# Rebalancing engine work in the expert loop and the final combine: down-weight loads, the second expert's low-part split, and the residual add

A Trainium2 kernel in raw Bass, reviewed for correctness before it was run.

## The reference

~~~python
import jax, jax.numpy as jnp
from jax import lax
import numpy as np
D_MODEL = 1024
BATCH = 1
SEQ = 128
DEPTH = 1
DEC_BATCH = 1
DEC_SEQ = 512
PAST_LEN = 128
GRID_W = 64
HEAD_DIM = 64
N_HEADS = D_MODEL // 128
N_KV_HEADS = N_HEADS // 4
KV_GROUP = N_HEADS // N_KV_HEADS
ATTN_CH = N_HEADS * HEAD_DIM
KV_CH = N_KV_HEADS * HEAD_DIM
CONV_CH = D_MODEL // 2
CONV_WIDTH = 31
POOL_WINDOWS = (2, 4, 8, 16)
POOL_GROUPS = 4
POOL_CH = D_MODEL // 2
POOL_GROUP_CH = POOL_CH // POOL_GROUPS
FOURIER_HEADS = 4
FOURIER_CH = D_MODEL // 2
FOURIER_HEAD_CH = FOURIER_CH // FOURIER_HEADS
MIX_WIDTH = ATTN_CH + CONV_CH + POOL_CH + FOURIER_CH
IN_COLS = ATTN_CH + 2 * KV_CH + 2 * CONV_CH + POOL_CH + FOURIER_CH
N_EXPERT_GROUPS = 4
EXPERTS_PER_GROUP = 4
N_EXPERTS = N_EXPERT_GROUPS * EXPERTS_PER_GROUP
TOP_K_IN_GROUP = 2
EXPERT_FF = D_MODEL // 4
ROPE_THETA = 10000.0
ROPE_PAIRS_PER_AXIS = HEAD_DIM // 4
Q_BLOCK = 128
EPS = 1e-6
N_MOD = 6
kernel_name = 'hybrid_flow_prefix_trunk_step'
def rms_norm(x, g):
    xf = x.astype(jnp.float32)
    y = xf * lax.rsqrt(jnp.mean(xf * xf, axis=-1, keepdims=True) + EPS)
    return (y * g.astype(jnp.float32)).astype(x.dtype)
def grid_rope(n_tokens):
    rows = n_tokens // GRID_W
    row = jnp.repeat(jnp.arange(rows), GRID_W).astype(jnp.float32)
    col = jnp.tile(jnp.arange(GRID_W), rows).astype(jnp.float32)
    inv = ROPE_THETA ** (-jnp.arange(ROPE_PAIRS_PER_AXIS, dtype=jnp.float32) / ROPE_PAIRS_PER_AXIS)
    ang = jnp.concatenate([row[:, None] * inv, col[:, None] * inv], axis=-1)
    return jnp.cos(ang)[:, None, :], jnp.sin(ang)[:, None, :]
def apply_rope(x, cos, sin):
    xf = x.astype(jnp.float32).reshape(*x.shape[:-1], HEAD_DIM // 2, 2)
    x0, x1 = xf[..., 0], xf[..., 1]
    out = jnp.stack([x0 * cos - x1 * sin, x0 * sin + x1 * cos], axis=-1)
    return out.reshape(x.shape).astype(x.dtype)
def gqa_attention(q, k, v):
    B, Lq = q.shape[0], q.shape[1]
    nb = Lq // Q_BLOCK
    qb = q.reshape(B, nb, Q_BLOCK, N_KV_HEADS, KV_GROUP, HEAD_DIM).transpose(1, 0, 2, 3, 4, 5)
    scale = HEAD_DIM ** -0.5
    def block(qblk):
        s = jnp.einsum('bqkgd,bskd->bkgqs', qblk, k).astype(jnp.float32) * scale
        p = jax.nn.softmax(s, axis=-1).astype(v.dtype)
        return jnp.einsum('bkgqs,bskd->bqkgd', p, v)
    o = lax.map(block, qb)
    return o.transpose(1, 0, 2, 3, 4, 5).reshape(B, Lq, ATTN_CH)
def conformer_conv(u2, w, b, ln_g, ln_b):
    a, gate = jnp.split(u2, 2, axis=-1)
    u = a * jax.nn.sigmoid(gate)
    y = lax.conv_general_dilated(u, w[:, None, :].astype(u.dtype), window_strides=(1,),
                                 padding=[(CONV_WIDTH // 2, CONV_WIDTH // 2)],
                                 dimension_numbers=('NWC', 'WIO', 'NWC'),
                                 feature_group_count=CONV_CH)
    yf = y.astype(jnp.float32) + b.astype(jnp.float32)
    mu = jnp.mean(yf, axis=-1, keepdims=True)
    var = jnp.mean(jnp.square(yf - mu), axis=-1, keepdims=True)
    yn = (yf - mu) * lax.rsqrt(var + EPS) * ln_g.astype(jnp.float32) + ln_b.astype(jnp.float32)
    return jax.nn.silu(yn).astype(u.dtype)
def multi_scale_pool(u, pool_w, pool_scale):
    B, L, _ = u.shape
    ug = u.reshape(B, L, POOL_GROUPS, POOL_GROUP_CH).astype(jnp.float32)
    cs = jnp.cumsum(ug, axis=1)
    cs = jnp.concatenate([jnp.zeros_like(cs[:, :1]), cs], axis=1)
    t = jnp.arange(L)
    outs = []
    for g, w in enumerate(POOL_WINDOWS):
        lo = jnp.clip(t - w // 2, 0, L)
        hi = jnp.clip(t + w - w // 2, 0, L)
        win_sum = cs[:, hi, g] - cs[:, lo, g]
        mean = win_sum / (hi - lo).astype(jnp.float32)[None, :, None]
        outs.append(mean - ug[:, :, g])
    pooled = jnp.stack(outs, axis=2).astype(u.dtype)
    mixed = jnp.einsum('blgc,gcd->blgd', pooled, pool_w)
    return mixed.reshape(B, L, POOL_CH) * pool_scale
def fourier_mix(u):
    B, L, _ = u.shape
    uh = u.reshape(B, L, FOURIER_HEADS, FOURIER_HEAD_CH).astype(jnp.float32)
    f = jnp.fft.fftn(uh, axes=(1, 3), norm='ortho').real
    return f.reshape(B, L, FOURIER_CH).astype(u.dtype)
def parallel_mixer(h, l, p, ctx_k, ctx_v, rope):
    B, L, _ = h.shape
    proj = h @ p['w_in'][l]
    o1 = ATTN_CH
    o2 = o1 + KV_CH
    o3 = o2 + KV_CH
    o4 = o3 + 2 * CONV_CH
    o5 = o4 + POOL_CH
    q, k, v, conv_in, pool_in, four_in = jnp.split(proj, [o1, o2, o3, o4, o5], axis=-1)
    q = rms_norm(q.reshape(B, L, N_HEADS, HEAD_DIM), p['q_norm'][l])
    k = rms_norm(k.reshape(B, L, N_KV_HEADS, HEAD_DIM), p['k_norm'][l])
    v = v.reshape(B, L, N_KV_HEADS, HEAD_DIM)
    if rope is None:
        keys, vals = k, v
    else:
        cos, sin = rope
        q = apply_rope(q, cos, sin)
        k_lat = apply_rope(k, cos, sin)
        keys = jnp.concatenate([ctx_k.astype(k.dtype), k_lat], axis=1)
        vals = jnp.concatenate([ctx_v.astype(v.dtype), v], axis=1)
    attn = gqa_attention(q, keys, vals)
    conv = conformer_conv(conv_in, p['conv_w'][l], p['conv_b'][l], p['conv_ln_g'][l], p['conv_ln_b'][l])
    pool = multi_scale_pool(pool_in, p['pool_w'][l], p['pool_scale'][l])
    four = fourier_mix(four_in)
    out = jnp.concatenate([attn, conv, pool, four], axis=-1) @ p['w_out'][l]
    return out, k, v
def hier_moe(h, l, p):
    B, L, D = h.shape
    T = B * L
    x = h.reshape(T, D)
    g_logits = (x @ p['router_group_w'][l] + p['router_group_b'][l]).astype(jnp.float32)
    g_prob = jax.nn.softmax(g_logits, axis=-1)
    g_idx = jnp.argmax(g_logits, axis=-1)
    g_w = jnp.take_along_axis(g_prob, g_idx[:, None], axis=-1)
    e_logits = (x @ p['router_expert_w'][l] + p['router_expert_b'][l]).astype(jnp.float32)
    e_logits = e_logits.reshape(T, N_EXPERT_GROUPS, EXPERTS_PER_GROUP)
    e_in = jnp.take_along_axis(e_logits, g_idx[:, None, None], axis=1)[:, 0]
    top_v, top_i = lax.top_k(e_in, TOP_K_IN_GROUP)
    top_p = jax.nn.softmax(top_v, axis=-1)
    local = jnp.sum(jax.nn.one_hot(top_i, EXPERTS_PER_GROUP, dtype=jnp.float32) * top_p[..., None], axis=1)
    gates = (jax.nn.one_hot(g_idx, N_EXPERT_GROUPS, dtype=jnp.float32)[:, :, None] * local[:, None, :])
    gates = gates.reshape(T, N_EXPERTS) * g_w
    hid = jax.nn.silu(jnp.einsum('td,edf->tef', x, p['moe_w_gate'][l])) * jnp.einsum('td,edf->tef', x, p['moe_w_up'][l])
    out = jnp.einsum('tef,efd->td', hid * gates[:, :, None].astype(hid.dtype), p['moe_w_down'][l])
    return out.reshape(B, L, D)
def trunk(x, cond, p, ctx_k_all, ctx_v_all, rope):
    ks, vs = [], []
    for l in range(DEPTH):
        mod = (jax.nn.silu(cond) @ p['w_ada'][l] + p['b_ada'][l])[:, None, :]
        sh1, sc1, g1, sh2, sc2, g2 = jnp.split(mod, N_MOD, axis=-1)
        hmix = rms_norm(x, p['norm_mix'][l]) * (1 + sc1) + sh1
        ctx_k = None if ctx_k_all is None else ctx_k_all[:, l]
        ctx_v = None if ctx_v_all is None else ctx_v_all[:, l]
        mix, k, v = parallel_mixer(hmix, l, p, ctx_k, ctx_v, rope)
        x = x + g1 * mix
        hffn = rms_norm(x, p['norm_ffn'][l]) * (1 + sc2) + sh2
        x = x + g2 * hier_moe(hffn, l, p)
        ks.append(k)
        vs.append(v)
    return rms_norm(x, p['final_norm']), ks, vs
def setup_inputs(seed: int = 0) -> dict:
    key = jax.random.key(seed)
    ks = jax.random.split(key, 32)
    f32 = jnp.float32
    D = D_MODEL
    def nrm(k, shape, scale):
        return jax.random.normal(k, shape, f32) * scale
    kv_shape = (DEC_BATCH, DEPTH, PAST_LEN, N_KV_HEADS, HEAD_DIM)
    return {
        'x_prompt': nrm(ks[0], (BATCH, SEQ, D), 1.0),
        'x_sample': nrm(ks[1], (DEC_BATCH, DEC_SEQ, D), 1.0),
        'cache_k': nrm(ks[2], kv_shape, 1.0),
        'cache_v': nrm(ks[3], kv_shape, 1.0),
        'c': nrm(ks[4], (DEC_BATCH, D), 1.0),
        'c_ctx': nrm(ks[5], (D,), 1.0),
        'w_ada': nrm(ks[6], (DEPTH, D, N_MOD * D), 0.5 * D ** -0.5),
        'b_ada': nrm(ks[7], (DEPTH, N_MOD * D), 0.02),
        'norm_mix': 1.0 + nrm(ks[8], (DEPTH, D), 0.02),
        'norm_ffn': 1.0 + nrm(ks[9], (DEPTH, D), 0.02),
        'w_in': nrm(ks[10], (DEPTH, D, IN_COLS), D ** -0.5),
        'w_out': nrm(ks[11], (DEPTH, MIX_WIDTH, D), MIX_WIDTH ** -0.5),
        'q_norm': 1.0 + nrm(ks[12], (DEPTH, HEAD_DIM), 0.02),
        'k_norm': 1.0 + nrm(ks[13], (DEPTH, HEAD_DIM), 0.02),
        'conv_w': nrm(ks[14], (DEPTH, CONV_WIDTH, CONV_CH), CONV_WIDTH ** -0.5),
        'conv_b': nrm(ks[15], (DEPTH, CONV_CH), 0.02),
        'conv_ln_g': 1.0 + nrm(ks[16], (DEPTH, CONV_CH), 0.02),
        'conv_ln_b': nrm(ks[17], (DEPTH, CONV_CH), 0.02),
        'pool_w': nrm(ks[18], (DEPTH, POOL_GROUPS, POOL_GROUP_CH, POOL_GROUP_CH), POOL_GROUP_CH ** -0.5),
        'pool_scale': 1.0 + nrm(ks[19], (DEPTH, POOL_CH), 0.1),
        'router_group_w': nrm(ks[20], (DEPTH, D, N_EXPERT_GROUPS), D ** -0.5),
        'router_group_b': nrm(ks[21], (DEPTH, N_EXPERT_GROUPS), 0.01),
        'router_expert_w': nrm(ks[22], (DEPTH, D, N_EXPERTS), D ** -0.5),
        'router_expert_b': nrm(ks[23], (DEPTH, N_EXPERTS), 0.01),
        'moe_w_gate': nrm(ks[24], (DEPTH, N_EXPERTS, D, EXPERT_FF), D ** -0.5),
        'moe_w_up': nrm(ks[25], (DEPTH, N_EXPERTS, D, EXPERT_FF), D ** -0.5),
        'moe_w_down': nrm(ks[26], (DEPTH, N_EXPERTS, EXPERT_FF, D), EXPERT_FF ** -0.5),
        'final_norm': 1.0 + nrm(ks[27], (D,), 0.02),
    }
def reference(x_prompt, x_sample, cache_k, cache_v, c, c_ctx, w_ada, b_ada, norm_mix, norm_ffn,
              w_in, w_out, q_norm, k_norm, conv_w, conv_b, conv_ln_g, conv_ln_b, pool_w, pool_scale,
              router_group_w, router_group_b, router_expert_w, router_expert_b,
              moe_w_gate, moe_w_up, moe_w_down, final_norm):
    p = {
        'w_ada': w_ada, 'b_ada': b_ada, 'norm_mix': norm_mix, 'norm_ffn': norm_ffn,
        'w_in': w_in, 'w_out': w_out, 'q_norm': q_norm, 'k_norm': k_norm,
        'conv_w': conv_w, 'conv_b': conv_b, 'conv_ln_g': conv_ln_g, 'conv_ln_b': conv_ln_b,
        'pool_w': pool_w, 'pool_scale': pool_scale,
        'router_group_w': router_group_w, 'router_group_b': router_group_b,
        'router_expert_w': router_expert_w, 'router_expert_b': router_expert_b,
        'moe_w_gate': moe_w_gate, 'moe_w_up': moe_w_up, 'moe_w_down': moe_w_down,
        'final_norm': final_norm,
    }
    y_prompt, ctx_ks, ctx_vs = trunk(x_prompt, c_ctx[None, :], p, None, None, None)
    new_cache_k = jnp.stack(ctx_ks, axis=1)
    new_cache_v = jnp.stack(ctx_vs, axis=1)
    rope = grid_rope(x_sample.shape[1])
    y_sample, _, _ = trunk(x_sample, c, p, cache_k, cache_v, rope)
    return (y_prompt, y_sample, new_cache_k, new_cache_v)
_drawn_inputs = setup_inputs
def setup_inputs(seed=0):
    import zlib
    import numpy as np
    out = dict(_drawn_inputs(seed))
    spreads = {}
    factors = {'cache_k': 8.0,
     'cache_v': 8.0,
     'norm_mix': 3.064,
     'norm_ffn': 4.735,
     'q_norm': 8.0,
     'k_norm': 2.81,
     'conv_b': 8.0,
     'conv_ln_g': 8.0,
     'conv_ln_b': 8.0,
     'pool_scale': 3.589,
     'router_group_b': 8.0,
     'router_expert_b': 21.829,
     'final_norm': 9.56}
    for name, (base, spread) in spreads.items():
        noise = np.random.default_rng([zlib.crc32(name.encode()), seed]).standard_normal(out[name].shape)
        drawn = base * np.exp(spread * noise) if base else spread * noise
        out[name] = __import__('jax').numpy.asarray(drawn.astype(out[name].dtype))
    for name, factor in factors.items():
        out[name] = (out[name] * factor).astype(out[name].dtype)
    return out
~~~

## The kernel before

This version passed the check below.

Parts that the change does not touch are left out, as marked.

~~~python
from contextlib import ExitStack
import numpy as np
import concourse.bass as bass
from concourse import mybir
P = 128
D = 1024
KB = D // P
N_LAT, N_CTX = 512, 128
TOK = N_LAT + N_CTX
TT = TOK // P
LT = N_LAT // P
HEADS, KV, HD = 8, 2, 64
GRP = HEADS // KV
QKV = (HEADS + 2 * KV) * HD
TAPS = 31
HALF = TAPS // 2
CU = HALF + N_LAT + HALF + N_CTX + HALF
CY = N_LAT + HALF + N_CTX
WINDOWS = (2, 4, 8, 16)
PPAD = 8
PU = PPAD + N_LAT + PPAD + N_CTX + PPAD
NE, EPG, NG, FF = 16, 4, 4, 256
CH = 256
CHUNK = KB * CH
NRAW = 4
EPS = 1e-6
ADA1 = 2 * D // CH
ADA2 = 4 * D // CH
W_IN = [(0, KB, n, CH) for n in (768, 1280, 1024, 1536, 1792, 2048)]
W_IN += [(k, 4, n, 512) for n in (0, 2304) for k in (0, 4)] + [(0, KB, 512, CH)]
N_WIN = len(W_IN)
N_CHAN = 6
ROW_C, ROW_NMIX, ROW_NFFN, ROW_FIN, ROW_BADA, ROW_CB, ROW_LG, ROW_LB, ROW_PS = 0, 16, 24, 32, 40, 88, 92, 96, 100
N_ROWS = 104
C_ID, C_DCH, C_DPR, C_EDGE, N_CST = 0, 128, 384, 640, 768
R_U, R_TID, R_E, R_IOTA, N_RT = 0, 128, 136, 152, 168
N_OV = 10
NTILE = NE + N_OV
def build(nc, x_prompt, x_sample, cache_k, cache_v, c, c_ctx, w_ada, b_ada, norm_mix, norm_ffn, w_in, w_out,
# ... lines 40 to 44 left out
    ALU, ACT, AX = mybir.AluOpType, mybir.ActivationFunctionType, mybir.AxisListType
    MUL, ADD, SUB = ALU.mult, ALU.add, ALU.subtract
    ZERO_SLOT = (ADA1 + N_WIN + ADA2 + 3) % NRAW
    RAW = 16512
    HL = RAW + 32768
    XT = HL + 32768
    R1 = XT + 20480
    R2 = R1 + 40960
    L = R2 + 40960
    SM = L + 40960
# ... lines 55 to 165 left out
    gates, slots = small("gates", [2, TT]), small("slots", [2, TT], i32)
    idx, tile_e = small("idx", [NTILE], i32), small("tile_e", [NTILE + 2], i32)
    idxc = [small(f"idxc{q}", [1], i32) for q in range(2)]
    npi, zero_i, ahead = small("npi", [1], i32), small("zero_i", [NTILE], i32), small("ahead", [8], i32)
    assert place[0] <= 229344, place[0]
    ctx = ExitStack()
    PS = ctx.enter_context(nc.psum_tensor("ps", [P, 4096], f32))
# ... lines 173 to 176 left out
    def sem(name):
        return ctx.enter_context(nc.semaphore(name))
    def sems(names):
        return [sem(n) for n in names.split()]
    x_in = [sem(f"x_in{t}") for t in range(TT)]
    raw_in = [sem(f"raw_in{s}") for s in range(NRAW)]
    cst_in, rows_in, tabs_in, dft_in, poolw_in, cache_in, out_sent, zlist_in, tiles_in, g1_in, rt_in, arow_in = sems(
        "cst_in rows_in tabs_in dft_in poolw_in cache_in out_sent zlist_in tiles_in g1_in rt_in arow_in")
    dve_chain, pool_chain = sems("dve_chain pool_chain")
    ones_set, rowsT, vec_made, cond_made, sq_made, var_made, rs_raw, xs_made, xT_ps, xn_made = sems(
        "ones_set rowsT vec_made cond_made sq_made var_made rs_raw xs_made xT_ps xn_made")
    ada_used, a1_made, a1T_ps, gain_made, hf_made, hhi_made, hlo_made = sems(
        "ada_used a1_made a1T_ps gain_made hf_made hhi_made hlo_made")
    hi_made, lo_made, win_used, pads_set, unit_ps, unit_out, glu_made, conv_made = sems(
        "hi_made lo_made win_used pads_set unit_ps unit_out glu_made conv_made")
    qk_var, qk_rsraw, qk_made, pooled_made, arow_fin, rows_sent = sems(
        "qk_var qk_rsraw qk_made pooled_made arow_fin rows_sent")
    sums_ps, mean_read, csq_made, fpq_ps, fpq_made, lnv_made, ln_raw, ln_app, silu_z, cmix_hi, cmix_lo = sems(
        "sums_ps mean_read csq_made fpq_ps fpq_made lnv_made ln_raw ln_app silu_z cmix_hi cmix_lo")
    pm_ps, pm_hi, pm_lo, fm_ps, fm_hi, fm_lo = sems("pm_ps pm_hi pm_lo fm_ps fm_hi fm_lo")
    khi_made, klo_made, vs_hi, vs_lo, kT_ps, kT_made = sems("khi_made klo_made vs_hi vs_lo kT_ps kT_made")
    qs_hi, qs_lo, qT_ps, qT_made, s_ps, nb_made, p_made, rd_made, diag_made, t_ps, pt_hi, pt_lo = sems(
        "qs_hi qs_lo qT_ps qT_made s_ps nb_made p_made rd_made diag_made t_ps pt_hi pt_lo")
    pv_ps, av_made, am_hi, am_lo, am_chain = sems("pv_ps av_made am_hi am_lo am_chain")
    wo_hi, wo_lo, wo_used, mo_ps, x2_made = sems(
        "wo_hi wo_lo wo_used mo_ps x2_made")
    h2_made, h2T_ps, h2T_made, lgT_ps, lgT_made, lg_ps = sems("h2_made h2T_ps h2T_made lgT_ps lgT_made lg_ps")
    h2_sent = [sem(f"h2_sent{s}") for s in range(2)]
    gsub_made, gexp_made, A_made, rank_ps, slots_made, list_sent, idx_in, np_made, first_lo = sems(
        "gsub_made gexp_made A_made rank_ps slots_made list_sent idx_in np_made first_lo")
    m_in = [sem(f"m_in{n}") for n in range(6)]
    xg_in = [sem(f"xg_in{q}") for q in range(2)]
    y_sent = [sem(f"y_sent{q}") for q in range(2)]
    g_hi, g_lo, u_hi, u_lo, dh_made, dl_made, xt_ps, xt_hi, xt_lo, gu_ps, sg_made, hid_made, ht_ps, ht_hi, ht_lo, dn_ps, ys_a, ys_b, idxc_made = sems(
        "g_hi g_lo u_hi u_lo dh_made dl_made xt_ps xt_hi xt_lo gu_ps sg_made hid_made ht_ps ht_hi ht_lo dn_ps ys_a ys_b idxc_made")
    ya_in = [sem(f"ya_in{t}") for t in range(TT)]
    yo_sent = [sem(f"yo_sent{s}") for s in range(2)]
    ya_scaled, x3_made, yo_made = sems("ya_scaled x3_made yo_made")
    wa = w_ada[0].rearrange("(k p) n -> p k n", p=P)
    wi = w_in[0].rearrange("(k p) n -> p k n", p=P)
    wo = w_out[0].rearrange("(k p) n -> p k n", p=P)
    w_g = moe_w_gate[0].rearrange("e (k p) n -> p e k n", p=P)
    w_u = moe_w_up[0].rearrange("e (k p) n -> p e k n", p=P)
    w_d = moe_w_down[0].rearrange("e (f p) n -> p e f n", p=P)
    y_slots = y_rows.rearrange("(p s) n -> p s n", s=NTILE)
    A2_FIRST = ADA1 + N_WIN
    WO_FIRST = A2_FIRST + ADA2
    N_WO = 8
    N_ROUND = ADA2 // NRAW
    def raw_count(n):
        return n % NRAW, 16 * (n // NRAW + 1)
    def wait_raw(eng, n):
        s, v = raw_count(n)
        eng.wait_ge(raw_in[s], v)
        return raw[s]
    UNIT_BANK = [2 * (u % 3) for u in range(2 * N_CHAN)] + [0, 1, 2, 3, 4] + [5, 6, 7, 0, 1] + [2, 3, 4, 5, 6]
    N_UNITS = len(UNIT_BANK)
    UNIT_WAIT = [max(u - 2, 0) for u in range(2 * N_CHAN)] + [10, 10, 11, 11, 12] + [12, 12, 12, 13, 14] + [15, 16, 17, 18, 19]
    def mixrow(k):
        return mix1[:, k] if k < 8 else mix2[:, 4 + k - 8] if k < 12 else mix2[:, k - 12]
    block = ctx.enter_context(nc.Block())
    @block.sync
    def _(sp):
        def chunk(n, src, k):
            s = n % NRAW
            sp.dma_start(raw[s][:, :].rearrange("p (k n) -> p k n", k=k), src).then_inc(raw_in[s], 16)
        def load_weights(e, q, m):
            src = (w_g, w_u, w_d)[m][:, bass.ds(e, 1), :, :].rearrange("p a k n -> p (a k) n")
            sp.dma_start(m_raw[3 * q + m][:, :].rearrange("p (k n) -> p k n", k=KB if m < 2 else 2), src).then_inc(m_in[3 * q + m], 16)
        sp.wait_ge(rows_in, 16 * 11)
        for n in range(A2_FIRST + NRAW):
            if n == 2:
                for t in range(TT):
                    sp.dma_start(x[:, t, :], x_sample[0, t * P:(t + 1) * P, :] if t < LT else x_prompt[0]).then_inc(x_in[t], 16)
            if NRAW <= n < ADA1 + NRAW:
                sp.wait_ge(ada_used, n - NRAW + 1)
            elif n >= ADA1 + NRAW:
                sp.wait_ge(lo_made, n - NRAW - ADA1 + 1)
            if n < ADA1:
                chunk(n, wa[:, :, n * CH:(n + 1) * CH], KB)
            elif n < A2_FIRST:
                k, nk, col, cols = W_IN[n - ADA1]
                chunk(n, wi[:, k:k + nk, col:col + cols], nk)
            else:
                a = n - A2_FIRST + ADA1
                chunk(n, wa[:, :, a * CH:(a + 1) * CH], KB)
# ... lines 263 to 267 left out
        with sp.Fori(1, ADA2 // NRAW) as r:
            for s in range(NRAW):
                sp.wait_ge(ada_used, r * NRAW + (ADA1 - NRAW + s + 1))
                chunk(A2_FIRST + s, wa[:, :, bass.ds(r * (NRAW * CH) + (ADA1 + s) * CH, CH)], KB)
        sp.wait_ge(qk_made, 1)
        sp.dma_start(new_k[0, 0].rearrange("s h d -> s (h d)"), qkv[:, LT, 512:640]).then_inc(out_sent, 16)
# ... lines 274 to 287 left out
        row = mod_rows.rearrange("c (v n) -> c v n", v=4)
        for cnd in range(2):
            sp.dma_start(g1t[:, cnd, :], row[cnd, 0].partition_broadcast(P)).then_inc(g1_in, 16)
        for cnd in range(2):
            sp.dma_start(sh2t[:, cnd, :], row[cnd, 1].partition_broadcast(P)).then_inc(tiles_in, 16)
            sp.dma_start(gain2t[:, cnd, :], row[cnd, 2].partition_broadcast(P)).then_inc(tiles_in, 16)
            sp.dma_start(g2t[:, cnd, :], row[cnd, 3].partition_broadcast(P)).then_inc(tiles_in, 16)
        sp.dma_start(fint[:, :], final_norm.partition_broadcast(P)).then_inc(tiles_in, 16)
        sp.dma_start(wr[:, :, 0:4], router_group_w[0].rearrange("(k p) n -> p k n", p=P)).then_inc(rt_in, 16)
        sp.dma_start(wr[:, :, 4:20], router_expert_w[0].rearrange("(k p) n -> p k n", p=P)).then_inc(rt_in, 16)
        sp.dma_start(rt[:, :], rt_d).then_inc(rt_in, 16)
        sp.dma_start(rbias[:, 0:4], router_group_b[0].partition_broadcast(P)).then_inc(rt_in, 16)
        sp.dma_start(rbias[:, 4:20], router_expert_b[0].partition_broadcast(P)).then_inc(rt_in, 16)
        for i in range(NRAW, N_WO):
            sp.wait_ge(wo_lo, i - NRAW + 1)
            n, cc = i // 4, i % 4
            chunk(WO_FIRST + i, wo[:, 4 * cc:4 * cc + 4, n * 512:(n + 1) * 512], 4)
        for t in range(TT):
            sp.wait_ge(h2_made, t + 1)
            sp.dma_start(h2_rows[t * P:(t + 1) * P, :], h2k[t][:, :]).then_inc(h2_sent[t % 2], 16)
            if t == 0:
                for m in range(3):
                    load_weights(0, 0, m)
        sp.wait_ge(lgT_ps, TT)
        for s in range(2):
            sp.wait_ge(h2_sent[s], 16 * ((TT - s + 1) // 2))
        for m in range(3):
            load_weights(1, 1, m)
        sp.wait_ge(first_lo, 1)
        load_weights(2, 0, 0)
        sp.wait_ge(np_made, 1)
        sp.wait_ge(first_lo, 4)
        last = sp.value_load(npi[0:1, 0:1], min_val=NE // 2 - 1, max_val=(NE + 8) // 2)
        def expert(i):
            return sp.value_load(tile_e[0:1, bass.ds(i, 1)], min_val=0, max_val=NE - 1)
        with sp.Fori(0, last) as r:
            for q in range(2):
                e2, e3 = expert(r * 2 + (q + 2)), expert(r * 2 + (q + 3))
                sp.wait_ge(u_lo, r * 2 + (q + 1))
                load_weights(e2, q, 1)
                sp.wait_ge(g_lo, r * 2 + (q + 2))
                load_weights(e3, 1 - q, 0)
                sp.wait_ge(dl_made, r * 2 + (q + 1))
                load_weights(e2, q, 2)
        for s in range(2):
            sp.wait_ge(y_sent[s], last * 16 + 32)
        for t in range(TT):
            sp.wait_ge(yo_made, t + 1)
            sp.dma_start(y_sample[0, t * P:(t + 1) * P, :] if t < LT else y_prompt[0], yo[t % 2][:, :]).then_inc(yo_sent[t % 2], 16)
        for s in range(2):
            sp.wait_ge(yo_sent[s], 16 * ((TT - s + 1) // 2))
        sp.wait_ge(rows_sent, 16)
        sp.wait_ge(list_sent, 160)
        sp.wait_ge(zlist_in, 32)
        sp.wait_ge(out_sent, 32)
    @block.tensor
    def _(pe):
# ... lines 345 to 378 left out
        unit = 0
        for j, (k0, nk, _, cols) in enumerate(W_IN):
            pe.wait_ge(lo_made, j + 1)
            hi = w_hi[j % 2][:, :].rearrange("p (k n) -> p k n", k=nk)
            lo = w_lo[j % 2][:, :].rearrange("p (k n) -> p k n", k=nk)
            ends = k0 + nk == KB
            for v in range(2 if j < N_CHAN else TT):
                u = unit + v
                if UNIT_WAIT[u] and k0 == 0:
# ... lines 388 to 453 left out
        for h in range(4):
            pe.wait_ge(pm_lo, min(h + 2, 4)) if h < 3 else pe.wait_ge(fm_lo, 1)
            out = pair((2 + h) % 3)
            for a, b in ((0, N_LAT), (N_LAT, TOK)):
# ... lines 458 to 553 left out
        used = AA[:, :, :, :].rearrange("p t g e -> p (t g e)")
        pe.matmul(bank(1, 0, TT * NE), rt[:, R_U:R_U + P], used, start=True, stop=True)
        pe.matmul(bank(1, 128, 128 + TT * NE), ones[:, :], used, start=True, stop=True).then_inc(rank_ps, 1)
        def tokens(r, q):
            pe.wait_ge(xg_in[q], r * 16 + 16)
# ... lines 559 to 561 left out
        def head(i, r_next, q, more):
            pe.wait_ge(u_lo, i + 1)
            pe.wait_ge(xt_lo, i + 1)
            for k in range(KB):
# ... lines 566 to 573 left out
        def tail(i, q):
            pe.wait_ge(ht_lo, i + 1)
            pe.wait_ge(dl_made, i + 1)
            pe.wait_ge(ys_a, i + 1)
            pe.wait_ge(ys_b, i + 1)
            for f in range(2):
                for n in range(2):
                    half = slice(n * 512, (n + 1) * 512)
                    mm = split_mm(bank(6 + n), ht_h[q][:, f, :], ht_l[q][:, f, :], d_hi[:, f, half], d_lo[:, f, half], f == 0, f == 1)
            mm.then_inc(dn_ps, 1)
        pe.wait_ge(np_made, 1)
        last = pe.value_load(npi[0:1, 0:1], min_val=NE // 2 - 1, max_val=(NE + 8) // 2)
        tokens(0, 0)
        pe.wait_ge(first_lo, 4)
        head(0, 0, 0, True)
        with pe.Fori(0, last) as r:
            head(r * 2 + 1, r + 1, 1, True)
            tail(r * 2, 0)
            head(r * 2 + 2, r + 1, 0, True)
            tail(r * 2 + 1, 1)
        head(last * 2 + 1, None, 1, False)
        tail(last * 2, 0)
        tail(last * 2 + 1, 1)
    @block.scalar
    def _(act):
        act.dma_start(cst[:, :], cst_d).then_inc(cst_in, 16)
        for row, src in ((ROW_C, c.rearrange("a (r p) -> (a r) p", p=P)),
                         (ROW_C + 8, c_ctx.rearrange("(r p) -> r p", p=P)),
                         (ROW_NMIX, norm_mix.rearrange("a (r p) -> (a r) p", p=P)),
# ... lines 603 to 608 left out
                         (ROW_PS, pool_scale.rearrange("a (r p) -> (a r) p", p=P))):
            act.dma_start(rows1[row:row + src.shape[0], :], src).then_inc(rows_in, 16)
        act.dma_start(rows2[0:4 * TAPS, :], conv_w[0].rearrange("w (r p) -> (w r) p", p=P)).then_inc(rows_in, 16)
        act.wait_ge(vec_made, 1)
# ... lines 613 to 631 left out
        UNITS_AT = [2, 4, 6, 8, 10, 12, 12, 17, 17, 22, 27]
        def split_hi(j):
            act.wait_ge(raw_in[(ADA1 + j) % NRAW], raw_count(ADA1 + j)[1])
            if j >= 2:
                if W_IN[j - 2][0] + W_IN[j - 2][1] < KB:
                    act.wait_ge(win_used, 1 if j - 2 < 8 else 2)
                else:
                    act.wait_ge(unit_ps, UNITS_AT[j - 2])
            act.activation(w_hi[j % 2][:, :], raw[(ADA1 + j) % NRAW][:, :], ACT.Copy).then_inc(hi_made, 1)
        act.wait_ge(gain_made, 1)
        for k in range(KB):
# ... lines 643 to 645 left out
            for cnd, (a, b) in enumerate(((0, N_LAT), (N_LAT, TOK))):
                act.activation(hf[k % 2][:, a:b], xn[:, k, a:b], ACT.Identity, bias=mods[:, k, cnd:cnd + 1],
                               scale=gain1[:, k, cnd:cnd + 1]).then_inc(hf_made, 1)
            act.wait_ge(hf_made, 2 * k + 2)
            act.activation(hT[:, k, 0, :], hf[k % 2][:, :], ACT.Copy).then_inc(hhi_made, 1)
# ... lines 651 to 655 left out
        for h in range(HEADS + KV):
            src = q_norm if h < HEADS else k_norm
            act.dma_start(qk_gain[:, h * HD:(h + 1) * HD], src[0].partition_broadcast(P)).then_inc(tabs_in, 16)
        act.wait_ge(pads_set, 2)
        unit = 0
# ... lines 661 to 741 left out
        def queries_hi(t):
            act.activation(qs[:, :, 0, :], qkv[:, bass.ds(t, 1), 0:512].rearrange("p a (h d) -> p (a h) d", h=HEADS), ACT.Copy).then_inc(qs_hi, 1)
        def queries_out(t):
            act.wait_ge(qT_ps, t + 1)
# ... lines 746 to 799 left out
        def gate_up_hi(q, count, u):
            act.wait_ge(m_in[3 * q + u], count)
            act.activation(gu_hi[q][:, :, u * FF:(u + 1) * FF], m_raw[3 * q + u][:, :].rearrange("p (k n) -> p k n", k=KB),
                           ACT.Copy).then_inc((g_hi, u_hi)[u], 1)
        def down_hi(q, count):
            act.wait_ge(m_in[3 * q + 2], count)
            act.activation(d_hi[:, :, :].rearrange("p f n -> p (f n)"), m_raw[3 * q + 2][:, :], ACT.Copy).then_inc(dh_made, 1)
        def logits_out(t):
            act.wait_ge(lgT_ps, t + 1)
# ... lines 809 to 836 left out
        def tail(i, r, q, next_down):
            act.wait_ge(dn_ps, i + 1)
            act.wait_ge(y_sent[q], r * 16 + 16)
            act.activation(ys[q][:, 0:512], bank(6), ACT.Copy).then_inc(ys_a, 1)
            if next_down:
                down_hi(1 - q, r * 16 + 16 + 16 * q)
            act.wait_ge(ys_a, i + 2)
            act.wait_ge(ys_b, i + 2)
            act.dma_start(y_slots[:, bass.ds(i, 1), :].rearrange("p a n -> p (a n)"), ys[q][:, :]).then_inc(y_sent[q], 16)
        act.wait_ge(np_made, 1)
        last = act.value_load(npi[0:1, 0:1], min_val=NE // 2 - 1, max_val=(NE + 8) // 2)
        tokens_hi(0, 0)
        head(0, 0, True)
        gate_up_hi(0, 32, 0)
        with act.Fori(0, last) as r:
            for q in range(2):
                gate_up_hi(q, r * 16 + 32, 1)
                head(r * 2 + (q + 1), 1 - q, True)
                gate_up_hi(1 - q, r * 16 + 32 + 16 * q, 0)
                tail(r * 2 + q, r, q, True)
        head(last * 2 + 1, 1, False)
        tail(last * 2, last, 0, True)
        tail(last * 2 + 1, last, 1, False)
        def scale_first(t):
            act.wait_ge(ya_in[t], 32)
            act.activation(ya[t][:, :], ya[t][:, :], ACT.Copy, scale=gates[:, 0, t:t + 1]).then_inc(ya_scaled, 1)
        scale_first(0)
        for t in range(TT):
            if t + 1 < TT:
                scale_first(t + 1)
            act.wait_ge(x3_made, t + 1)
            if t >= 2:
                act.wait_ge(sq_made, 2 * TT + t - 1)
            act.activation(ysq[t % 2][:, :], x[:, t, :], ACT.Square, accum_out=ss[:, t:t + 1]).then_inc(sq_made, 1)
            act.wait_ge(var_made, 3 + t)
            act.activation(rs_x[:, t:t + 1], var_x[:, t:t + 1], ACT.Sqrt).then_inc(rs_raw, 1)
    @block.gpsimd
    def _(pool):
        def link(ins, n=[0]):
            ins.then_inc(pool_chain, 1)
            n[0] += 1
            pool.wait_ge(pool_chain, n[0])
        for n, (s, v) in enumerate(((y_sent[0], 16), (y_sent[1], 16), (ys_a, 1), (ys_b, 1), (g_lo, 2), (u_lo, 2))):
            pool.memset(ahead[:, n:n + 1], 0).then_inc(s, v)
        pool.memset(ones[:, :], 1.0).then_inc(ones_set, 1)
        link(pool.memset(zero_i[:, :], 0))
        pool.dma_start(slot_list.rearrange("(p s) a -> p (s a)", p=P), zero_i[:, :]).then_inc(zlist_in, 16)
        def split_lo(j):
            pool.wait_ge(hi_made, j + 1)
            pool.tensor_tensor(w_lo[j % 2][:, :], raw[(ADA1 + j) % NRAW][:, :], w_hi[j % 2][:, :].bitcast(f32), SUB).then_inc(lo_made, 1)
        split_lo(0)
        pool.wait_ge(hlo_made, KB)
        pool.memset(cu[:, :, :], 0.0).then_inc(pads_set, 1)
        pool.memset(pool_u[:, :, :], 0.0).then_inc(pads_set, 1)
        for j in range(1, N_WIN):
            split_lo(j)
        for g, w in enumerate(WINDOWS):
            pool.wait_ge(unit_out, 8 + g + 1)
            src, have, a, b, s = pool_u[:, g, :], 1, 0, PU, 0
            while have < w:
                dst = pool_t[s][:, :]
                if have == 1:
                    a, b = 1, PU
                    link(pool.tensor_tensor(dst[:, a:b], src[:, a - 1:b - 1], src[:, a:b], ADD))
                else:
                    h = have // 2
                    a, b = a + h, b - h
                    link(pool.tensor_tensor(dst[:, a:b], src[:, a - h:b - h], src[:, a + h:b + h], ADD))
                src, have, s = dst, have * 2, 1 - s
            assert a <= PPAD and b >= PU - PPAD
            for q, (e, left) in enumerate(((PPAD, True), (PPAD + N_LAT, False), (2 * PPAD + N_LAT, True), (2 * PPAD + TOK, False))):
                n = w // 2
                e0 = e if left else e - n
                col = C_EDGE + (g * 4 + q) * 8
                link(pool.tensor_tensor(src[:, e0:e0 + n], src[:, e0:e0 + n], cst[:, col:col + n], MUL))
            mid = slice(PPAD, PU - PPAD)
            link(pool.tensor_scalar(src[:, mid], src[:, mid], 1.0 / w, None, MUL))
            ins = pool.tensor_tensor(pool_u[:, g, mid], src[:, mid], pool_u[:, g, mid], SUB)
            if g < 3:
                link(ins)
        ins.then_inc(pooled_made, 1)
        pool.wait_ge(ada_used, ADA1 + ADA2)
        link(pool.memset(zeros[:, :], 0.0))
        pool.dma_start(y_slots[:, NE:NTILE, :], zeros[:, :].unsqueeze(1).broadcast_to([P, N_OV, D])).then_inc(zlist_in, 16)
        pool.wait_ge(am_lo, 2 * TT)
        for i in range(N_WO):
            pool.wait_ge(wo_hi, i + 1)
            pool.tensor_tensor(w_lo[i % 2][:, :], raw[(WO_FIRST + i) % NRAW][:, :], w_hi[i % 2][:, :].bitcast(f32), SUB).then_inc(wo_lo, 1)
        def gate_up_lo(q, n, u):
            pool.wait_ge((g_hi, u_hi)[u], n + 1)
            cols = slice(u * FF, (u + 1) * FF)
            pool.tensor_tensor(gu_lo[q][:, :, cols], m_raw[3 * q + u][:, :].rearrange("p (k n) -> p k n", k=KB),
                               gu_hi[q][:, :, cols].bitcast(f32), SUB).then_inc(first_lo, 1)
        def down_lo(q):
            pool.tensor_tensor(d_lo[:, :, :].rearrange("p f n -> p (f n)"), m_raw[3 * q + 2][:, :],
                               d_hi[:, :, :].rearrange("p f n -> p (f n)").bitcast(f32), SUB).then_inc(dl_made, 1)
        def gather(q):
            pool.indirect_dma_start(xg[q][:, :], None, h2_rows, bass.IndirectOffsetOnAxis(ap=idxc[q][:, 0:1], axis=0)).then_inc(xg_in[q], 16)
        gate_up_lo(0, 0, 0)
        gate_up_lo(0, 0, 1)
        pool.wait_ge(rt_in, 80)
        link(pool.tensor_copy(tid[:, :], rt[:, R_TID:R_TID + TT]))
        pool.wait_ge(zlist_in, 16)
        pool.wait_ge(slots_made, 1)
        for a in range(2):
            for t in range(TT):
                pool.indirect_dma_start(slot_list, bass.IndirectOffsetOnAxis(ap=slots[:, a, t:t + 1], axis=0), tid[:, t:t + 1], None).then_inc(list_sent, 16)
        pool.wait_ge(list_sent, 160)
        pool.dma_start(idx[:, :], slot_list.rearrange("(p s) a -> p (s a)", p=P)).then_inc(idx_in, 16)
        pool.wait_ge(idx_in, 16)
        for s in range(2):
            pool.wait_ge(h2_sent[s], 16 * ((TT - s + 1) // 2))
        for q in range(2):
            pool.tensor_copy(idxc[q][:, :], idx[:, q:q + 1]).then_inc(idxc_made, 1)
            pool.wait_ge(idxc_made, q + 1)
            gather(q)
        gate_up_lo(1, 1, 0)
        gate_up_lo(1, 1, 1)
        pool.wait_ge(np_made, 1)
        last = pool.value_load(npi[0:1, 0:1], min_val=NE // 2 - 1, max_val=(NE + 8) // 2)
        def look_up(i, q):
            pool.wait_ge(xt_ps, i - 1)
            pool.tensor_tensor(ahead[:, 6:7], zero_i[:, 0:1], zero_i[:, 0:1], ADD)
            pool.tensor_copy(idxc[q][:, :], idx[:, bass.ds(i, 1)]).then_inc(idxc_made, 1)
            pool.wait_ge(idxc_made, i + 1)
            pool.tensor_tensor(ahead[:, 7:8], zero_i[:, 0:1], zero_i[:, 0:1], ADD)
            gather(q)
        with pool.Fori(0, last) as r:
            for q in range(2):
                look_up(r * 2 + (q + 2), q)
                pool.wait_ge(dh_made, r * 2 + (q + 1))
                down_lo(q)
        for q in range(2):
            pool.wait_ge(dh_made, last * 2 + (q + 1))
            down_lo(q)
        for s in range(2):
            pool.wait_ge(y_sent[s], last * 16 + 32)
        pool.tensor_tensor(idxc[0][:, :], idx[:, 0:1], idx[:, 0:1], ADD).then_inc(idxc_made, 1)
        for t in range(TT):
            for a, y in ((0, ya), (1, yb)):
                pool.indirect_dma_start(y[t][:, :], None, y_rows, bass.IndirectOffsetOnAxis(ap=slots[:, a, t:t + 1], axis=0)).then_inc(ya_in[t], 16)
    @block.vector
    def _(dve):
        def link(ins, n=[0]):
            ins.then_inc(dve_chain, 1)
            n[0] += 1
            dve.wait_ge(dve_chain, n[0])
        def refine(y, v, tmp):
            link(dve.reciprocal(y, y))
            link(dve.tensor_tensor(tmp, y, y, MUL))
            link(dve.tensor_tensor(tmp, tmp, v, MUL))
            link(dve.tensor_scalar(tmp, tmp, -0.5, 1.5, MUL, ADD))
            link(dve.tensor_tensor(y, y, tmp, MUL))
        dve.wait_ge(rowsT, 1)
# ... lines 991 to 1160 left out
        for t in range(TT):
            cnd = 0 if t < LT else 1
            link(dve.scalar_tensor_tensor(out=h2k[t][:, :], in0=x[:, t, :], scalar=rs_x[:, t:t + 1], in1=gain2t[:, cnd, :], op0=MUL, op1=MUL))
            dve.tensor_tensor(h2k[t][:, :], h2k[t][:, :], sh2t[:, cnd, :], ADD).then_inc(h2_made, 1)
        def first_of(dst, flags):
            link(dve.tensor_copy(seen[:, :, :], flags[:, :, 0:1]))
# ... lines 1167 to 1221 left out
        ov_incl = cum[0][:, 8:24]
        link(dve.tensor_scalar(ovf[:, :], rt[:, R_IOTA:R_IOTA + N_OV], ov_incl[:, NE - 1:NE], None, ALU.is_lt))
        link(dve.tensor_reduce(npf[:, :], ovf[:, :].rearrange("p (o a) -> p a o", a=2)[:, 0:1, :], AX.X, ADD))
        link(dve.tensor_scalar(npf[:, :], npf[:, :], NE / 2 - 1.0, None, ADD))
        dve.tensor_copy(npi[:, :], npf[:, :])
        link(dve.tensor_tensor(ovt[:, :, :], ov_incl.unsqueeze(1).broadcast_to([P, N_OV, NE]),
                               rt[:, R_IOTA:R_IOTA + N_OV].unsqueeze(2).broadcast_to([P, N_OV, NE]), ALU.is_le))
        link(dve.tensor_reduce(ovf[:, :], ovt[:, :, :], AX.X, ADD))
        link(dve.tensor_scalar(ovf[:, :], ovf[:, :], float(NE - 1), None, ALU.min))
        dve.tensor_copy(tile_e[:, NE:NTILE], ovf[:, :])
        dve.memset(tile_e[:, NTILE:NTILE + 2], 0)
        dve.tensor_copy(tile_e[:, 0:NE], rt[:, R_E:R_E + NE]).then_inc(np_made, 1)
        link(dve.tensor_scalar(fl[:, :, :], rank[:, :, :], float(P), None, ALU.is_ge))
        for m in range(2, TT):
            link(dve.scalar_tensor_tensor(out=fl[:, :, :], in0=rank[:, :, :], scalar=float(m * P), in1=fl[:, :, :], op0=ALU.is_ge, op1=ADD))
        link(dve.tensor_tensor(c1[:, :], ov_incl, n_ov[:, :], SUB))
        link(dve.tensor_tensor(c1[:, :], c1[:, :], rt[:, R_E:R_E + NE], SUB))
        link(dve.tensor_scalar(c1[:, :], c1[:, :], float(NE - 1), None, ADD))
        link(dve.tensor_scalar(smap[:, :, :], fl[:, :, :], 1.0, None, ALU.is_ge))
        link(dve.tensor_tensor(smap[:, :, :], smap[:, :, :], c1[:, :].unsqueeze(1).broadcast_to([P, TT, NE]), MUL))
        link(dve.scalar_tensor_tensor(out=smap[:, :, :], in0=fl[:, :, :], scalar=1.0 - P * NTILE, in1=smap[:, :, :], op0=MUL, op1=ADD))
        link(dve.scalar_tensor_tensor(out=smap[:, :, :], in0=rank[:, :, :], scalar=float(NTILE), in1=smap[:, :, :], op0=MUL, op1=ADD))
        link(dve.tensor_tensor(smap[:, :, :], smap[:, :, :], rt[:, R_E:R_E + NE].unsqueeze(1).broadcast_to([P, TT, NE]), ADD))
        for a, A in enumerate((A1, A2)):
            flat = A[:, :, :, :].rearrange("p t g e -> p t (g e)")
            link(dve.tensor_tensor(flat, flat, smap[:, :, :], MUL))
            link(dve.tensor_reduce(posf[:, a, :], flat, AX.X, ADD))
        dve.tensor_copy(slots[:, :, :], posf[:, :, :]).then_inc(slots_made, 1)
        def gate_up_lo(q, n, u):
            dve.wait_ge((g_hi, u_hi)[u], n + 1)
            cols = slice(u * FF, (u + 1) * FF)
            dve.tensor_tensor(gu_lo[q][:, :, cols], m_raw[3 * q + u][:, :].rearrange("p (k n) -> p k n", k=KB),
                              gu_hi[q][:, :, cols].bitcast(f32), SUB).then_inc((g_lo, u_lo)[u], 1)
        def tokens_lo(n, q):
            dve.wait_ge(xt_hi, n + 1)
# ... lines 1257 to 1260 left out
            dve.tensor_tensor(hid[:, :], sg[:, :], bank(2 + q, FF, 2 * FF), MUL).then_inc(hid_made, 1)
            if more:
                tokens_lo(i + 1, 1 - q)
            dve.wait_ge(ht_hi, i + 1)
            dve.tensor_tensor(ht_l[q][:, :, :].rearrange("p f n -> p (f n)"), bank(4, 0, FF),
                              ht_h[q][:, :, :].rearrange("p f n -> p (f n)").bitcast(f32), SUB).then_inc(ht_lo, 1)
        def tail(i, r, q):
            dve.wait_ge(dn_ps, i + 1)
            dve.wait_ge(y_sent[q], r * 16 + 16)
            dve.tensor_copy(ys[q][:, 512:D], bank(7)).then_inc(ys_b, 1)
        dve.wait_ge(np_made, 1)
        last = dve.value_load(npi[0:1, 0:1], min_val=NE // 2 - 1, max_val=(NE + 8) // 2)
        tokens_lo(0, 0)
        head(0, 0, True)
        gate_up_lo(0, 2, 0)
        with dve.Fori(0, last) as r:
            for q in range(2):
                gate_up_lo(q, r * 2 + (q + 2), 1)
                head(r * 2 + (q + 1), 1 - q, True)
                gate_up_lo(1 - q, r * 2 + (q + 3), 0)
                tail(r * 2 + q, r, q)
        head(last * 2 + 1, 1, False)
        tail(last * 2, last, 0)
        tail(last * 2 + 1, last, 1)
        def combine(t):
            cnd = 0 if t < LT else 1
            dve.wait_ge(ya_scaled, t + 1)
            link(dve.scalar_tensor_tensor(out=ya[t][:, :], in0=yb[t][:, :], scalar=gates[:, 1, t:t + 1], in1=ya[t][:, :], op0=MUL, op1=ADD))
            link(dve.tensor_tensor(ya[t][:, :], ya[t][:, :], g2t[:, cnd, :], MUL))
            dve.tensor_tensor(x[:, t, :], x[:, t, :], ya[t][:, :], ADD).then_inc(x3_made, 1)
        def finish(t):
            col = slice(t, t + 1)
            dve.wait_ge(sq_made, 2 * TT + t + 1)
            dve.tensor_scalar(var_x[:, col], ss[:, col], 1.0 / D, EPS, MUL, ADD).then_inc(var_made, 1)
            dve.wait_ge(rs_raw, 3 + t)
            refine(rs_x[:, col], var_x[:, col], nw[:, col])
            if t >= 2:
                dve.wait_ge(yo_sent[t % 2], 16 * (t // 2))
            dve.scalar_tensor_tensor(out=yo[t % 2][:, :], in0=x[:, t, :], scalar=rs_x[:, col], in1=fint[:, :], op0=MUL, op1=MUL).then_inc(yo_made, 1)
        combine(0)
        for t in range(TT):
            if t + 1 < TT:
                combine(t + 1)
            finish(t)
    ctx.close()
def constants():
    p = np.arange(P)
    cst = np.zeros((P, N_CST), np.float32)
    cst[:, C_ID:C_ID + P] = np.eye(P)
    ang = 2 * np.pi * np.outer(p, p) / P
    cst[:, C_DCH:C_DCH + P] = np.cos(ang)
    cst[:, C_DCH + P:C_DCH + 2 * P] = -np.sin(ang)
    cst[:, C_DPR:C_DPR + P] = np.cos(ang) / P
    cst[:, C_DPR + P:C_DPR + 2 * P] = np.sin(ang) / P
    for g, w in enumerate(WINDOWS):
        n = w // 2
        for q in range(4):
            length = N_LAT if q < 2 else N_CTX
            for i in range(n):
                t = i if q % 2 == 0 else length - n + i
                cnt = min(t + w - n, length) - max(t - n, 0)
                cst[:, C_EDGE + (g * 4 + q) * 8 + i] = w / cnt
    rt = np.zeros((P, N_RT), np.float32)
    rt[:, R_U:R_U + P] = p[:, None] < p[None, :]
    rt[:, R_TID:R_TID + TT] = p[:, None] + P * np.arange(TT)
    rt[:, R_E:R_E + NE] = np.arange(NE)
    rt[:, R_IOTA:R_IOTA + N_OV] = np.arange(N_OV)
    n = np.arange(N_LAT)
# ... lines 1329 to 1335 left out
_INS = ['x_prompt', 'x_sample', 'cache_k', 'cache_v', 'c', 'c_ctx', 'w_ada', 'b_ada', 'norm_mix', 'norm_ffn', 'w_in',
# ... lines 1337 to 1339 left out
_OUTS = [(1, N_CTX, D), (1, N_LAT, D), (1, 1, N_CTX, KV, HD), (1, 1, N_CTX, KV, HD)]
def kernel(**inputs):
# ... lines 1342 to 1346 left out
    for name, a in [(n, inputs[n]) for n in _INS] + list(tables.items()):
        a = np.ascontiguousarray(a)
        arrays[f"in_{name}_dram"] = a
        args.append(nc.dram_tensor(f"in_{name}_dram", a.shape, mybir.dt.from_np(a.dtype), kind="ExternalInput").ap())
    for i, shape in enumerate(_OUTS):
        args.append(nc.dram_tensor(f"out_{i}_dram", shape, mybir.dt.float32, kind="ExternalOutput").ap())
    for name, shape, dt in (("mod_rows", (2, 4 * D), mybir.dt.float32), ("h2_rows", (TOK, D), mybir.dt.float32),
                            ("slot_list", (P * NTILE, 1), mybir.dt.int32), ("y_rows", (P * NTILE, D), mybir.dt.float32)):
        args.append(nc.dram_tensor(name, shape, dt, kind="Internal").ap())
# ... lines 1356 to 1359 left out
~~~

## The change

The change spreads work over queues and engines that have slack in the MoE phase. Down-projection weight loads move from the sync queue to the ScalarE queue, so gate and up prefetches no longer stand behind `dl_made`. The low-part split of the second expert's gate and up weights moves from GpSimd to VectorE, with the seed counts of `g_lo` and `u_lo` and the `first_lo` waits lowered to match. In the last phase GpSimd takes over the residual add into `x` through a new semaphore `y_made`, and scaling and combining run two tiles ahead of the norm.

~~~diff
--- before.py
+++ after.py
@@ -210,9 +210,9 @@
     g_hi, g_lo, u_hi, u_lo, dh_made, dl_made, xt_ps, xt_hi, xt_lo, gu_ps, sg_made, hid_made, ht_ps, ht_hi, ht_lo, dn_ps, ys_a, ys_b, idxc_made = sems(
         "g_hi g_lo u_hi u_lo dh_made dl_made xt_ps xt_hi xt_lo gu_ps sg_made hid_made ht_ps ht_hi ht_lo dn_ps ys_a ys_b idxc_made")
     ya_in = [sem(f"ya_in{t}") for t in range(TT)]
     yo_sent = [sem(f"yo_sent{s}") for s in range(2)]
-    ya_scaled, x3_made, yo_made = sems("ya_scaled x3_made yo_made")
+    ya_scaled, y_made, x3_made, yo_made = sems("ya_scaled y_made x3_made yo_made")
     wa = w_ada[0].rearrange("(k p) n -> p k n", p=P)
     wi = w_in[0].rearrange("(k p) n -> p k n", p=P)
     wo = w_out[0].rearrange("(k p) n -> p k n", p=P)
     w_g = moe_w_gate[0].rearrange("e (k p) n -> p e k n", p=P)
@@ -233,17 +233,17 @@
     N_UNITS = len(UNIT_BANK)
     UNIT_WAIT = [max(u - 2, 0) for u in range(2 * N_CHAN)] + [10, 10, 11, 11, 12] + [12, 12, 12, 13, 14] + [15, 16, 17, 18, 19]
     def mixrow(k):
         return mix1[:, k] if k < 8 else mix2[:, 4 + k - 8] if k < 12 else mix2[:, k - 12]
+    def load_weights(eng, e, q, m):
+        src = (w_g, w_u, w_d)[m][:, bass.ds(e, 1), :, :].rearrange("p a k n -> p (a k) n")
+        eng.dma_start(m_raw[3 * q + m][:, :].rearrange("p (k n) -> p k n", k=KB if m < 2 else 2), src).then_inc(m_in[3 * q + m], 16)
     block = ctx.enter_context(nc.Block())
     @block.sync
     def _(sp):
         def chunk(n, src, k):
             s = n % NRAW
             sp.dma_start(raw[s][:, :].rearrange("p (k n) -> p k n", k=k), src).then_inc(raw_in[s], 16)
-        def load_weights(e, q, m):
-            src = (w_g, w_u, w_d)[m][:, bass.ds(e, 1), :, :].rearrange("p a k n -> p (a k) n")
-            sp.dma_start(m_raw[3 * q + m][:, :].rearrange("p (k n) -> p k n", k=KB if m < 2 else 2), src).then_inc(m_in[3 * q + m], 16)
         sp.wait_ge(rows_in, 16 * 11)
         for n in range(A2_FIRST + NRAW):
             if n == 2:
                 for t in range(TT):
@@ -306,30 +306,28 @@
             sp.wait_ge(h2_made, t + 1)
             sp.dma_start(h2_rows[t * P:(t + 1) * P, :], h2k[t][:, :]).then_inc(h2_sent[t % 2], 16)
             if t == 0:
                 for m in range(3):
-                    load_weights(0, 0, m)
+                    load_weights(sp, 0, 0, m)
         sp.wait_ge(lgT_ps, TT)
         for s in range(2):
             sp.wait_ge(h2_sent[s], 16 * ((TT - s + 1) // 2))
         for m in range(3):
-            load_weights(1, 1, m)
+            load_weights(sp, 1, 1, m)
         sp.wait_ge(first_lo, 1)
-        load_weights(2, 0, 0)
+        load_weights(sp, 2, 0, 0)
         sp.wait_ge(np_made, 1)
-        sp.wait_ge(first_lo, 4)
+        sp.wait_ge(first_lo, 2)
         last = sp.value_load(npi[0:1, 0:1], min_val=NE // 2 - 1, max_val=(NE + 8) // 2)
         def expert(i):
             return sp.value_load(tile_e[0:1, bass.ds(i, 1)], min_val=0, max_val=NE - 1)
         with sp.Fori(0, last) as r:
             for q in range(2):
                 e2, e3 = expert(r * 2 + (q + 2)), expert(r * 2 + (q + 3))
                 sp.wait_ge(u_lo, r * 2 + (q + 1))
-                load_weights(e2, q, 1)
+                load_weights(sp, e2, q, 1)
                 sp.wait_ge(g_lo, r * 2 + (q + 2))
-                load_weights(e3, 1 - q, 0)
-                sp.wait_ge(dl_made, r * 2 + (q + 1))
-                load_weights(e2, q, 2)
+                load_weights(sp, e3, 1 - q, 0)
         for s in range(2):
             sp.wait_ge(y_sent[s], last * 16 + 32)
         for t in range(TT):
             sp.wait_ge(yo_made, t + 1)
@@ -583,9 +581,9 @@
             mm.then_inc(dn_ps, 1)
         pe.wait_ge(np_made, 1)
         last = pe.value_load(npi[0:1, 0:1], min_val=NE // 2 - 1, max_val=(NE + 8) // 2)
         tokens(0, 0)
-        pe.wait_ge(first_lo, 4)
+        pe.wait_ge(first_lo, 2)
         head(0, 0, 0, True)
         with pe.Fori(0, last) as r:
             head(r * 2 + 1, r + 1, 1, True)
             tail(r * 2, 0)
@@ -849,10 +847,13 @@
         head(0, 0, True)
         gate_up_hi(0, 32, 0)
         with act.Fori(0, last) as r:
             for q in range(2):
+                e2 = act.value_load(tile_e[0:1, bass.ds(r * 2 + (q + 2), 1)], min_val=0, max_val=NE - 1)
                 gate_up_hi(q, r * 16 + 32, 1)
                 head(r * 2 + (q + 1), 1 - q, True)
+                act.wait_ge(dl_made, r * 2 + (q + 1))
+                load_weights(act, e2, q, 2)
                 gate_up_hi(1 - q, r * 16 + 32 + 16 * q, 0)
                 tail(r * 2 + q, r, q, True)
         head(last * 2 + 1, 1, False)
         tail(last * 2, last, 0, True)
@@ -860,11 +861,12 @@
         def scale_first(t):
             act.wait_ge(ya_in[t], 32)
             act.activation(ya[t][:, :], ya[t][:, :], ACT.Copy, scale=gates[:, 0, t:t + 1]).then_inc(ya_scaled, 1)
         scale_first(0)
+        scale_first(1)
         for t in range(TT):
-            if t + 1 < TT:
-                scale_first(t + 1)
+            if t + 2 < TT:
+                scale_first(t + 2)
             act.wait_ge(x3_made, t + 1)
             if t >= 2:
                 act.wait_ge(sq_made, 2 * TT + t - 1)
             act.activation(ysq[t % 2][:, :], x[:, t, :], ACT.Square, accum_out=ss[:, t:t + 1]).then_inc(sq_made, 1)
@@ -875,9 +877,9 @@
         def link(ins, n=[0]):
             ins.then_inc(pool_chain, 1)
             n[0] += 1
             pool.wait_ge(pool_chain, n[0])
-        for n, (s, v) in enumerate(((y_sent[0], 16), (y_sent[1], 16), (ys_a, 1), (ys_b, 1), (g_lo, 2), (u_lo, 2))):
+        for n, (s, v) in enumerate(((y_sent[0], 16), (y_sent[1], 16), (ys_a, 1), (ys_b, 1), (g_lo, 1), (u_lo, 1))):
             pool.memset(ahead[:, n:n + 1], 0).then_inc(s, v)
         pool.memset(ones[:, :], 1.0).then_inc(ones_set, 1)
         link(pool.memset(zero_i[:, :], 0))
         pool.dma_start(slot_list.rearrange("(p s) a -> p (s a)", p=P), zero_i[:, :]).then_inc(zlist_in, 16)
@@ -949,10 +951,8 @@
         for q in range(2):
             pool.tensor_copy(idxc[q][:, :], idx[:, q:q + 1]).then_inc(idxc_made, 1)
             pool.wait_ge(idxc_made, q + 1)
             gather(q)
-        gate_up_lo(1, 1, 0)
-        gate_up_lo(1, 1, 1)
         pool.wait_ge(np_made, 1)
         last = pool.value_load(npi[0:1, 0:1], min_val=NE // 2 - 1, max_val=(NE + 8) // 2)
         def look_up(i, q):
             pool.wait_ge(xt_ps, i - 1)
@@ -974,8 +974,11 @@
         pool.tensor_tensor(idxc[0][:, :], idx[:, 0:1], idx[:, 0:1], ADD).then_inc(idxc_made, 1)
         for t in range(TT):
             for a, y in ((0, ya), (1, yb)):
                 pool.indirect_dma_start(y[t][:, :], None, y_rows, bass.IndirectOffsetOnAxis(ap=slots[:, a, t:t + 1], axis=0)).then_inc(ya_in[t], 16)
+        for t in range(TT):
+            pool.wait_ge(y_made, t + 1)
+            pool.tensor_tensor(x[:, t, :], x[:, t, :], ya[t][:, :], ADD).then_inc(x3_made, 1)
     @block.vector
     def _(dve):
         def link(ins, n=[0]):
             ins.then_inc(dve_chain, 1)
@@ -1269,8 +1272,10 @@
             dve.wait_ge(y_sent[q], r * 16 + 16)
             dve.tensor_copy(ys[q][:, 512:D], bank(7)).then_inc(ys_b, 1)
         dve.wait_ge(np_made, 1)
         last = dve.value_load(npi[0:1, 0:1], min_val=NE // 2 - 1, max_val=(NE + 8) // 2)
+        gate_up_lo(1, 1, 0)
+        gate_up_lo(1, 1, 1)
         tokens_lo(0, 0)
         head(0, 0, True)
         gate_up_lo(0, 2, 0)
         with dve.Fori(0, last) as r:
@@ -1285,10 +1290,9 @@
         def combine(t):
             cnd = 0 if t < LT else 1
             dve.wait_ge(ya_scaled, t + 1)
             link(dve.scalar_tensor_tensor(out=ya[t][:, :], in0=yb[t][:, :], scalar=gates[:, 1, t:t + 1], in1=ya[t][:, :], op0=MUL, op1=ADD))
-            link(dve.tensor_tensor(ya[t][:, :], ya[t][:, :], g2t[:, cnd, :], MUL))
-            dve.tensor_tensor(x[:, t, :], x[:, t, :], ya[t][:, :], ADD).then_inc(x3_made, 1)
+            dve.tensor_tensor(ya[t][:, :], ya[t][:, :], g2t[:, cnd, :], MUL).then_inc(y_made, 1)
         def finish(t):
             col = slice(t, t + 1)
             dve.wait_ge(sq_made, 2 * TT + t + 1)
             dve.tensor_scalar(var_x[:, col], ss[:, col], 1.0 / D, EPS, MUL, ADD).then_inc(var_made, 1)
@@ -1297,11 +1301,12 @@
             if t >= 2:
                 dve.wait_ge(yo_sent[t % 2], 16 * (t // 2))
             dve.scalar_tensor_tensor(out=yo[t % 2][:, :], in0=x[:, t, :], scalar=rs_x[:, col], in1=fint[:, :], op0=MUL, op1=MUL).then_inc(yo_made, 1)
         combine(0)
+        combine(1)
         for t in range(TT):
-            if t + 1 < TT:
-                combine(t + 1)
+            if t + 2 < TT:
+                combine(t + 2)
             finish(t)
     ctx.close()
 def constants():
     p = np.arange(P)
~~~

## The check

The check is the build for the chip, then a run in the instruction-level simulator with its race detector on. The run must end, and the outputs must be finite and agree with the reference within bounds. The ways it can end:

A. it passes
B. a data race: two accesses to the same memory (SBUF, PSUM or DRAM) that nothing orders, a PSUM bank conflict among them
C. a semaphore race: a wait that different increments can meet, or an increment or clear that is not ordered with a wait and can change what the wait sees
D. deadlock or hang: instructions wait on each other for ever, whether the build finds the cycle, the simulator stops, or the run times out
E. NaN or inf turns up in an output or on the way
F. wrong values: finite, but they differ from the reference by more than the check allows
G. a read of memory that was never written or still holds another tile's data, or an access out of bounds
H. the build refuses the kernel: no space, an operand or instruction that the hardware rules do not allow, or a check of the builder such as low-precision accumulation
I. the chip stops the program with an error

## The review, before the run

**Low-part counts.** GpSimd now seeds `(g_lo, 1), (u_lo, 1)`, and VectorE's `gate_up_lo(1, 1, 0)` and `gate_up_lo(1, 1, 1)` bring each to 2. That equals the old seed, so every later count is unchanged.
- `first_lo` is now raised only twice, by expert 0's gate and up. SP and PE wait for 2, and SP's earlier wait for 1 still holds.
- PE `head(0)` needs `u_lo >= 1` (the seed) plus `first_lo >= 2`. `head(1)` needs `u_lo >= 2`, which only VectorE's second split supplies. Its gate split comes earlier on the same engine, the pattern later experts already use.
- The seed memsets open GpSimd's stream. VectorE reaches its increments after consuming PE results that waited on GpSimd's `lo_made`, so the two sources are ordered.

**Reuse of `m_raw` by SP, trips 0 and 1.**
- `u_lo >= 1` frees `m_raw[1]`; its real reader is covered by `first_lo >= 2`.
- `g_lo >= 2` frees `m_raw[3]` after VectorE has read expert 1.
- `u_lo >= 2` frees `m_raw[4]`, and `g_lo >= 3` frees `m_raw[0]`.
- Each low split waits for its high split, so ScalarE's read is covered too.

**Down loads on ScalarE.** At step j = 2r+q the code waits `dl_made, r * 2 + (q + 1)` and refills `m_raw[3q+2]`, which held expert j. GpSimd's `down_lo(j)` waited on `dh_made`, so both readers are finished.
- Consumers: tail 0 wants `m_in[5] >= 16` (SP's first load). Tail 1 wants `m_in[2] >= 32` (issued at j=0). Tail 2 wants `m_in[5] >= 32` (issued at j=1). The last one wants `last*16+16`, which is 1+`last` loads.
- Two queues now increment `m_in[2]` and `m_in[5]`. ScalarE has waited for SP's 16 in `down_hi` before issuing its own load, so the increments are ordered.
- `tile_e` is read after `np_made`. The largest index is 2·12+1 = 25, inside 28 entries.

**Deadlock in the loop.** At step j ScalarE has issued j+1 `down_hi` calls, which is what `down_lo(j)` needs. GpSimd's preceding `look_up` wants `xt_ps >= j+1`, which PE reaches before `head(j+1)`; ScalarE has already passed that head. No cycle results. VectorE's new wait for `g_hi >= 2` depends on ScalarE work and SP loads placed before the expert loop. SP issues `load_weights(sp, 1, 1, m)` without waiting for VectorE's expert phase.

**Final phase.** GpSimd issues all ten gathers before its first `pool.wait_ge(y_made, t + 1)`, so `scale_first(2)` cannot starve.
- VectorE writes `ya[t]` and raises `y_made`; GpSimd adds into `x[:, t, :]` and raises `x3_made`; ScalarE squares.
- VectorE reads `x` in `finish` only after `sq_made` and `rs_raw`, which follow that square. This covers the read after write on `x`.
- Inside `combine` the first operation keeps its `link`. The skill page "VectorE: DVE Perf Modes" says the drain alone does not protect a same-engine read after write, and this link does.
- Two-ahead order: `combine(3)` needs `scale_first(3)`, which follows ScalarE's Sqrt for tile 0. That needs only `finish(0)`'s variance, already issued. No cycle.
- `ya` and `yb` have a buffer per tile, so running further ahead reuses nothing.

**Build rules and numerics.** The GpSimd add touches only SBUF. One more semaphore makes about 156, under the 256 on the core, of which some are reserved. Arithmetic and operand order are unchanged.

**Least trusted place.** `gu_lo[1]` is now first written by VectorE, and the memory map is not shown. An earlier user on GpSimd's side that shares those bytes, such as the `rt` read for `tid`, would no longer be ordered before it. Visible earlier users on other engines are covered: VectorE's `g_hi >= 2` reaches back through SP's `h2_sent` and `lgT_ps` waits, and VectorE has itself passed the routing stage. An unseen wait for `first_lo` above 2 would hang; none appears in the shown code.

Chances: A 88%, B 5%, C 2%, D 2%, E 0.5%, F 1%, G 0.5%, H 0.5%, I 0.5%.
Forecast: A

## The result

The version passed the check.

## Why

The check passed, so the simulator found no race, hang or wrong value. No earlier try and no run with a part left out is shown. The line-by-line reasons below rest on reading.

**Seeds and `first_lo`.** GpSimd seeds `(g_lo, 1), (u_lo, 1)`. VectorE's `gate_up_lo(1, 1, 0)` and `gate_up_lo(1, 1, 1)` raise each to 2, the level the old seed gave alone. All later counts therefore keep their meaning.

SP's first `sp.wait_ge(g_lo, r * 2 + (q + 2))` wants 2 before it reloads `m_raw[3]`, and VectorE's split of expert 1 supplies that second count. Had the seed stayed at 2, this wait would have been open at once, and the load could have overwritten weights still being split. PE's `u_lo` wait in `head(1)` would likewise have been open before the low parts of expert 1 were made.

`first_lo` now reaches only 2, so a wait for 4 left on SP or PE would have hung. Expert 0's up buffer, `m_raw[1]`, stays guarded by `sp.wait_ge(first_lo, 2)`, which is needed because the seed alone satisfies SP's first `u_lo` wait.

**Down weights on the ScalarE queue.** At step j = 2r+q, `act.wait_ge(dl_made, r * 2 + (q + 1))` stands before `load_weights(act, e2, q, 2)`. GpSimd raises `dl_made` after reading `m_raw[3q+2]`, and it waits for `dh_made` first, so ScalarE's own read has also completed. Without that wait, the load could have changed the buffer under GpSimd.

The loads match the waits. `m_in[2]` and `m_in[5]` each receive one load from SP and `last` from ScalarE. The largest wait is `last*16+16`.

Each new load into a slot follows the use of the previous one, so two loads never share one of these two semaphores in flight. That matters because the skill page "DMA: Bandwidth & Descriptors" says that a wait can pass early when two transfers in flight share a semaphore.

**Place of the load in ScalarE's stream.** Its `dl_made` wait comes after `head(j+1)` and before `tail(j)`. GpSimd needs `xt_ps >= j+1` and `dh_made >= j+1` to answer. Tails 0 to j−1 and the first call, which is in lines left out, supply the j+1 `down_hi` calls. A wait for one more `dl_made` would need the `down_hi` call inside `tail(j)`, which comes later in the same stream, and would hang.

**Residual add on GpSimd.** The order is `y_made`, then GpSimd's add into `x[:, t, :]`, then `x3_made`, then ScalarE's Square, then `sq_made`. `finish(t)` waits `dve.wait_ge(sq_made, 2 * TT + t + 1)`, so VectorE reads the new `x`. Raising `y_made` on the first operation of `combine` would have let GpSimd add a product that lacked `g2t`.

All ten gathers are issued before GpSimd's first `y_made` wait. With that wait moved inside the gather loop, each later gather would have stood behind a combine.

**Running two tiles ahead.** `ya[t]` and `yb[t]` are separate for each tile, so no reuse arises. `combine(3)` needs `scale_first(3)`, which follows the Sqrt of tile 0. `finish(0)` is already issued at that point.

The evidence does not settle trip counts of `last` other than the one these inputs gave, nor whether the change is faster.

## On a chip

The pass leaves open how the new engine balance behaves in time: the skill page "SBUF — State Buffer" describes a port pair shared by VectorE and GpSimd, and GpSimd's new add can wait on it while VectorE combines. In the lines shown, completion semaphores guard the cross-engine reads that the change adds, so no new order seen there rests on timing. No chip run is shown.

## The review in hindsight

The forecast was right. The deciding step was to treat the lowered seeds, the lowered `first_lo` waits and VectorE's two added splits as one account: "That equals the old seed, so every later count is unchanged." It then checked what each threshold releases, buffer by buffer, and did not stop at matching totals.

The second strong step was to follow the `dl_made` wait through GpSimd to `xt_ps` and `dh_made`. That showed that ScalarE had already issued everything GpSimd needs from it.

The place named as least trusted was `gu_lo[1]`, whose first writer moves to VectorE. It depended on a memory map that is printed only in part, and the pass closes it for this run. The "j+1 `down_hi` calls" also rest on a first call in lines left out, which the loads and the count in the first shown tail support. No real flaw in the argument stands out.

## What to carry to other kernels

When work moves from one engine to another, list every semaphore the old engine raised. Then recompute the seeds and all waits together, asking of each threshold which buffer it releases and whether the last reader has raised it. When a transfer moves to another queue, check that its issuer waits for all readers of the old contents, and that no earlier transfer on the same semaphore is still in flight, unless every wait counts both transfers. When an update leaves the engine that later reads it, trace the semaphore chain that orders the read after it.
